# A change to a kernel

A Trainium2 kernel in raw Bass. Each change is traced through the code before it is run; then its result is given, and at the end why.

## The inputs

From the reference program:

~~~python
D_MODEL = 1024
BATCH = 1
SEQ = 512
DEPTH = 2
N_MIXERS = 4
EXPAND = 2
D_INNER = EXPAND * D_MODEL
EPS = 1e-6
SSD_HEAD_DIM = 64
SSD_HEADS = D_INNER // SSD_HEAD_DIM
SSD_GROUPS = 8
SSD_HPG = SSD_HEADS // SSD_GROUPS
SSD_STATE = 128
SSD_CONV = 5
SSD_CHUNK = 128
SSD_CONV_DIM = D_INNER + 2 * SSD_GROUPS * SSD_STATE
SSD_PROJ = D_INNER + SSD_CONV_DIM + 2 * SSD_HEADS
GLA_HEADS = 4
GLA_DK = D_MODEL // 2 // GLA_HEADS
GLA_DV = D_INNER // GLA_HEADS
GLA_RANK = 16
GLA_NORMALIZER = 16.0
GLA_CHUNK = 64
GLA_QK = GLA_HEADS * GLA_DK
GLA_PROJ = 2 * GLA_QK + 2 * D_INNER + 2 * GLA_RANK
HY_ORDER = 2
HY_SHORT = 3
HY_EMB = 33
HY_BANDS = (HY_EMB - 1) // 2
HY_FFN = 64
HY_INNER = 2
HY_FAST_PCT = 0.3
HY_SLOW_PCT = 1.5
HY_TARGET = 1e-2
HY_PROJ = (HY_ORDER + 2) * D_INNER
HY_FILT = 2 * HY_ORDER * D_INNER
ML_HEADS = 4
ML_DH = D_INNER // ML_HEADS
ML_DK = ML_DH // 2
ML_CONV = 5
ML_CHUNK = 64
ML_PROJ = 3 * D_INNER + 4 * ML_HEADS
DEPTH_2 = 1
CONV_CH = D_MODEL // 2
def setup_inputs(seed=0):
    out = dict(first_inputs(seed))
    for name, value in second_inputs(seed + 1).items():
        if name != "x":
            out[name + "_2"] = value
    return out
def setup_inputs(seed=0):
    import zlib
    import numpy as np
    out = dict(_drawn_inputs(seed))
    spreads = {}
    factors = {'ssd_d': 5.594,
     'ssd_gnorm': 3.005,
     'gla_norm': 3.199,
     'gla_b_gate': 8.0,
     'gla_onorm': 6.421,
     'norm_mix_g_2': 6.617,
     'conv_b_2': 4.364,
     'conv_ln_g_2': 7.59,
     'conv_ln_b_2': 8.0,
     'q_norm_g_2': 8.0,
     'kv_norm_g_2': 8.0,
     'norm_xattn_g_2': 8.0,
     'norm_mem_g_2': 8.0,
     'norm_mlp_g_2': 10.12,
     'final_norm_g_2': 7.969}
    for name, (base, spread) in spreads.items():
        noise = np.random.default_rng([zlib.crc32(name.encode()), seed]).standard_normal(out[name].shape)
        drawn = base * np.exp(spread * noise) if base else spread * noise
        out[name] = jnp.asarray(drawn.astype(out[name].dtype))
    for name, factor in factors.items():
        out[name] = (out[name] * factor).astype(out[name].dtype)
    return out
~~~

## The kernel

This version passes the check below. Parts that the changes do not touch are left out, as marked.

~~~python
from concourse import mybir
from contextlib import ExitStack
F32 = mybir.dt.float32
F32R = mybir.dt.float32r
I32 = mybir.dt.int32
ACT = mybir.ActivationFunctionType
ALU = mybir.AluOpType
AX = mybir.AxisListType
P = 128
T = 512
NT = T // P
D = 1024
KT = D // P
# ... lines 14 to 16 left out
SG = 8
SH = 32
HPG = SH // SG
HD = 64
GW = SI // SG
GH = 4
# ... lines 23 to 47 left out
def mm3(pe, out, lh, ll, rh, rl, first, last, skip=False):
# ... lines 49 to 55 left out
def add_units(c, views, tiles, m=P):
    first = len(c.units)
    for v in views:
# ... lines 59 to 62 left out
        c.tiles_before.append(c.tiles_before[-1] + tiles)
# ... lines 64 to 69 left out
    cut = [w[:, n % WS, 0:kt * cols].rearrange("p (k m) -> p k m", k=kt) for w in (c.w_hi, c.w_lo)]
# ... lines 71 to 96 left out
def free_value(c, t):
    return c.bank_free[t % SB], t // SB + 1
# ... lines 99 to 116 left out
def refine_rstd(dve, done, n, r, tmp, sums, width, eps=EPS):
    dve.tensor_scalar(tmp, sums, -0.5 / width, -0.5 * eps, ALU.mult, ALU.add).then_inc(done, 1)
# ... lines 119 to 123 left out
    dve.scalar_tensor_tensor(out=r, in0=tmp, scalar=1.5, in1=r, op0=ALU.add, op1=ALU.mult).then_inc(done, 1)
    dve.wait_ge(done, n + 4)
def square_tile(c, act, m, final, gain=None):
    n = c.squared
    c.squared += 1
    act.wait_ge(*final)
# ... lines 130 to 135 left out
def add_squares(c, pool, accs=None, tiles=KT):
    accs = accs or [c.sumsq]
    for m in range(tiles):
        for acc in accs:
# ... lines 140 to 144 left out
            else:
                pool.wait_ge(c.square_added, n)
                pool.tensor_tensor(acc[:, :], acc[:, :], c.sq[:, n % 2, :], ALU.add).then_inc(c.square_added, 1)
class NextNorm:
    def __init__(self, c, gain, sums=1):
# ... lines 150 to 152 left out
        self.ones = c.norms_summed
        self.squares = c.squares_ahead + KT * sums
# ... lines 155 to 159 left out
def scale_tile(c, act, nx, m, final):
    act.wait_ge(*final)
    act.activation(c.uh[:, m, :], c.h[:, m, :], ACT.Copy, scale=nx.gain(m)).then_inc(c.v_rounded, 1)
# ... lines 163 to 166 left out
def next_products(c, pe, nx):
    stream_products(c, pe, nx.n, lambda j: c.uh[:, j, :], lambda j: c.ul[:, j, :],
                    ready=lambda j: (c.v_rest, nx.v + j + 1))
    pe.wait_ge(c.square_added, nx.squares)
    pe.matmul(c.q[0][:, :], c.ones[:, :], c.sumsq[:, :], start=True, stop=True).then_inc(c.summed, 1)
    stream_products(c, pe, nx.n + 1, lambda j: c.uh[:, j, :], lambda j: c.ul[:, j, :])
def next_rough(c, act, nx):
    for n in (nx.n + 1, nx.n + 2):
        split_hi(c, act, n)
    act.wait_ge(c.summed, nx.ones + 1)
    act.activation(c.rstd, c.q[0][:, :], ACT.Ln, scale=1.0 / D, bias=c.eps[:, 0:1]).then_inc(c.rooted, 1)
    act.wait_ge(c.rooted, 2 * nx.ones + 1)
    act.activation(c.rstd, c.rstd, ACT.Exp, scale=-0.5).then_inc(c.rooted, 1)
    split_hi(c, act, nx.n + 3)
def next_fine(c, dve, nx):
    for n in (nx.n + 1, nx.n + 2):
        split_lo(c, dve, n)
    dve.wait_ge(c.rooted, 2 * nx.ones + 2)
# ... lines 185 to 188 left out
SSD_ROUNDS = SG + 2
SSD_AT = {(g, half): (g + 2, 4 + 3 * half) for g in range(SG) for half in range(2)}
SSD_AT[SG - 2, 1] = (SG + 1, 0)
SSD_OUT = {at: unit for unit, at in SSD_AT.items()}
def ssd_units(c, A):
    w_in, w_out = A["ssd_w_in"][0], A["ssd_w_out"][0]
    kview = lambda c0: w_in[:, c0:c0 + P].rearrange("(k p) m -> p k m", p=P)
    X0, B0, C0 = SI, 2 * SI, 2 * SI + SG * P
# ... lines 197 to 199 left out
    for i in range(NI):
        for k in range(NU):
# ... lines 202 to 205 left out
            elif k in (0, 1) and 0 < i <= SG:
                add_units(c, [kview((i - 1) * GW + k * P)], 1)
            elif k in (2, 3, 5, 6) and i < SG:
# ... lines 209 to 214 left out
def ssd_stage(nc, c, A, plan, gain):
# ... lines 216 to 221 left out
    nx = NextNorm(c, gain)
    with ExitStack() as ctx:
# ... lines 224 to 230 left out
        cum_rows = nc.dram_tensor("ssd_cum_rows", (NT, SG, 2, HPG, P), F32, kind="Internal").ap()
        cum_pairs = nc.dram_tensor("ssd_cum_pairs", (2, SG, 2, 2, T), F32, kind="Internal").ap()
# ... lines 233 to 236 left out
        with ExitStack() as pre:
            pb = lambda n, s, d=F32: pre.enter_context(nc.sbuf_tensor("dt_" + n, s, d))
# ... lines 239 to 241 left out
            squares = pb("squares", [P, D])
# ... lines 243 to 285 left out
            def _(pool):
                pool.memset(c.ones[:, :], 1.0).then_inc(s_zero, 1)
# ... lines 288 to 294 left out
                sel(out=c.ident_r[:, :], in_=c.ones[:, :], compare_op=ALU.is_equal, fill=0.0, base=0,
                    pattern=[[-1, P]], channel_multiplier=1).then_inc(s_const, 1)
                sel(out=c.ge[:, :], in_=c.ones[:, :], compare_op=ALU.is_ge, fill=0.0, base=0,
                    pattern=[[1, P]], channel_multiplier=-1).then_inc(s_const, 1)
                sel(out=c.le[:, :], in_=c.ones[:, :], compare_op=ALU.is_ge, fill=0.0, base=0,
# ... lines 300 to 348 left out
            def _(act):
                act.preload_act_table_set(LN_EXP)
                for t in range(NT):
# ... lines 352 to 354 left out
                    act.activation(squares[:, :], xrow[:, t, :], ACT.Square, accum_out=ssq[:, t:t + 1])\
# ... lines 356 to 376 left out
                act.wait_ge(*free_value(c, dt_tile))
# ... lines 378 to 387 left out
            def _(dve):
# ... lines 389 to 403 left out
                dve.tensor_scalar(s1[:, :], e[:, :], 2.0, None, ALU.add).then_inc(s_v, 1)
# ... lines 405 to 412 left out
                for j, d in enumerate((13, 11, 9, 7, 5, 3)):
                    dve.wait_ge(s_v, 5 + j)
                    dve.scalar_tensor_tensor(out=ser[:, :], in0=ser[:, :], scalar=1.0 / d, in1=s2[:, :],
                                             op0=ALU.add, op1=ALU.mult).then_inc(s_v, 1)
# ... lines 417 to 419 left out
                dve.scalar_tensor_tensor(out=ser[:, :], in0=ser[:, :], scalar=1.0, in1=s1[:, :],
                                         op0=ALU.add, op1=ALU.mult).then_inc(s_d1, 1)
                dve.tensor_scalar(raw[:, :], raw[:, :], 0.0, None, ALU.max).then_inc(s_d1, 1)
                dve.wait_ge(s_d1, 2)
                dve.scalar_tensor_tensor(out=dt[:, :], in0=ser[:, :], scalar=2.0, in1=raw[:, :],
                                         op0=ALU.mult, op1=ALU.add).then_inc(s_d1, 1)
# ... lines 426 to 430 left out
                dve.tensor_tensor_scan(cum[0:32, :], go[0:32, :], la[0:32, :], 0.0, ALU.mult, ALU.add)\
                   .then_inc(s_v, 1)
                dve.tensor_tensor_scan(cum[32:64, ::-1], go[32:64, ::-1], la[32:64, ::-1], 0.0, ALU.mult,
                                       ALU.add).then_inc(s_v, 1)
# ... lines 435 to 470 left out
        squares = mm[:, :, :, :].rearrange("p t h l -> p t (h l)")
        q = c.q
        (s_center, s_tap, s_silu, s_zsilu, s_tx, s_cb, s_xp, s_xw, s_cbm, s_cut,
         s_join, s_decay, s_t2, s_m, s_y, s_con, s_st, s_int, s_ee, s_asm, s_sq, s_nrm,
# ... lines 475 to 480 left out
        G = range(SG)
# ... lines 482 to 485 left out
        for g in range(1, SG):
# ... lines 487 to 490 left out
        def conv_tile(g, j):
            return (2 * g, 2 * g + 1, 2 * SG + g, 3 * SG + g)[j]
# ... lines 493 to 509 left out
        def _(sp):
# ... lines 511 to 528 left out
            for j in range(RING, NT * SG):
                i, k = (j - RING) // NT + 1, (j - RING) % NT + 3
                after.setdefault(unit_from(i, k) + 4, []).append(j)
            for g in range(1, SG):
# ... lines 533 to 544 left out
                    sp.wait_ge(s_cw, 16 * 12)
                    load_steps(n - first - 5)
                if n == first + 9:
                    load_exponents(0)
                for j in after.get(n, ()):
                    if j > 0:
                        load_steps(j)
                    else:
                        load_exponents(-j)
            c.load_gate_weights(sp)
            load_unit(c, sp, end + 3)
        @part.gpsimd
        def _(pool):
            pool.wait_ge(s_go, 3)
            pool.wait_ge(s_ut, KT)
            def complete(g, p):
                base = 6 * g + 3 * p
                for d, a in ((0, slice(P, T)), (1, slice(0, T - P))):
                    pool.wait_ge(s_asm, base + 2 + d)
                    if d:
                        pool.wait_ge(s_fin, base + 1)
                    pool.tensor_tensor(y[:, p, a], y[:, p, a], parts[:, d * (T - P):(d + 1) * (T - P)],
                                       ALU.add).then_inc(s_fin, 1)
                pool.wait_ge(s_fin, base + 2)
                pool.wait_ge(s_zsilu, g + 1)
                pool.tensor_tensor(y[:, p, :], y[:, p, :], zs[:, g % 2, p, :], ALU.mult).then_inc(s_fin, 1)
            def join_steps(i, k):
                for pg, t in JOIN.get((i, k), ()):
                    pool.wait_ge(s_cut, 4 * pg + t + 1)
                    flat_steps = [steps[:, (4 * pg + t) % RING, d, :, :].rearrange("p h l -> p (h l)") for d in range(2)]
                    pool.tensor_tensor(flat_steps[0], flat_steps[0], flat_steps[1], ALU.add).then_inc(s_join, 1)
            for i, k in slots:
# ... lines 577 to 582 stand in the diff
                if k == 7:
                    join_steps(i, k)
                    complete(g, 0)
                if 2 <= k <= 5:
                    t = k - 2
                    pool.wait_ge(s_cbm, 2 * g + 2)
                    n = 4 * g + t
                    ways = [work[:, j, :] for j in (n % 2, 2)]
                    if n >= 2:
                        pool.wait_ge(s_m, n - 1)
                    for d in range(2):
                        if d and n:
                            pool.wait_ge(s_t2, 3 * n)
                        pool.tensor_tensor(ways[d].rearrange("p (h l) -> p h l", h=HPG),
                                           again(cbm[:, d, t * P:(t + 1) * P], HPG),
                                           spread(head(dtc, d, t, g), P), ALU.mult).then_inc(s_t2, 1)
                    pool.wait_ge(s_t2, 3 * n + 2)
                    pool.tensor_tensor(ways[0], ways[0], ways[1], ALU.add).then_inc(s_t2, 1)
                if k < 7:
                    join_steps(i, k)
            c.second_mixer_set_up(pool, [(s_nrm, SG), (s_y, 4 * SG), (s_st, 7 * SG), (s_m, 4 * SG)])
            add_squares(c, pool)
        @part.tensor
        def _(pe):
            def y_intra(g, t):
                pe.wait_ge(s_m, 4 * g + t + 1)
                if t == 0:
                    pe.wait_ge(s_xp, 3 * g + 3)
                    pe.wait_ge(s_xw, 4 * g + 4)
                for p in range(2):
                    for h in range(2):
# ... lines 614 to 631 left out
            def y_inter(g, p, d):
                dst = q[(2, 3, 4, 2)[2 * p + d]]
                if (p, d) == (0, 0):
                    pe.wait_ge(s_st, 7 * g + 7)
                if (p, d) == (1, 0) and g:
                    pe.wait_ge(s_rs, 2 * g - 1)
                if (p, d) == (1, 1):
                    pe.wait_ge(s_asm, 6 * g + 2)
                for t in (range(1, NT) if d == 0 else range(NT - 1)):
                    j = t - 1 if d == 0 else 2 - t
                    a = slice(d * GW + p * P, d * GW + (p + 1) * P)
                    b = slice(t * P, (t + 1) * P)
                    last = pe.matmul(dst[:, b], st[:, j, a], cmat(g)[:, b], start=True, stop=True)
                last.then_inc(s_int, 1)
            for i, k in slots:
                g, f = i - 1, i - 2
                n = unit_in(i, k)
                if n is not None:
                    if (i, k) in SSD_OUT:
                        pe.wait_ge(s_yl, SSD_OUT[i, k][0] + 1)
                        stream_products(c, pe, n, lambda j: yh[:, j, :], lambda j: yl[:, j, :])
                    else:
                        stream_products(c, pe, n, lambda j: c.uh[:, j, :], lambda j: c.ul[:, j, :])
                if (i, k) == (0, 4):
                    pe.wait_ge(s_v, 13)
                    pe.wait_ge(s_h, KT)
                    for j, src in enumerate((dt, la, cum)):
                        for t in range(NT):
                            last = pe.transpose(q[1 + j][:, t * 64:(t + 1) * 64], src[:, t * P:(t + 1) * P],
                                                c.ident[0:64, 0:64])
                    last.then_inc(s_t, 1)
                if (i, k) == (0, 5):
# ... lines 664 to 672 stand in the diff
                if k == 0:
                    pe.wait_ge(s_silu, g + 1)
                    if g == 0:
                        pe.wait_ge(s_v, 17)
                        pe.wait_ge(s_a, 5)
                    if g:
                        pe.wait_ge(s_asm, 6 * g)
                    for t in range(NT):
                        for j in range(2):
                            a = (t % 2) * GW + j * P
                            pe.transpose(q[t // 2][:, a:a + P], xt[:, g % 2, j, t * P:(t + 1) * P],
                                         c.ident[:, :])
                    for t in range(NT):
                        last = pe.transpose(q[2][:, t * P:(t + 1) * P], bct[:, 0, t * P:(t + 1) * P],
                                            c.ident[:, :])
                    last.then_inc(s_tx, 1)
                    for t in range(NT):
                        b = slice(t * P, (t + 1) * P)
                        last = pe.matmul(q[3][:, b], bct[:, 0, b], cmat(g)[:, b], start=True, stop=True)
                    last.then_inc(s_cb, 1)
                if 2 <= k <= 4:
                    contributions(g, k - 2)
                if 3 <= k <= 6:
                    y_intra(g, k - 3)
                if k == 6:
                    for d in range(2):
                        y_inter(g, 0, d)
                    y_inter(g, 1, 0)
                if k == 7:
                    y_inter(g, 1, 1)
            next_products(c, pe, nx)
        @part.scalar
        def _(act):
            act.wait_ge(s_par, 2)
            for i, k in slots:
# ... lines 708 to 735 left out
                if pi == NI - 1 and pk in (4, 7):
                    for j in range(4):
                        final = free_value(c, tile_of(pi, pk) + j)
                        scale_tile(c, act, nx, (pk - 4) // 3 * 4 + j, final)
                        square_tile(c, act, (pk - 4) // 3 * 4 + j, final)
# ... lines 741 to 754 left out
                if k == 1 and f in G:
                    act.wait_ge(s_fin, 6 * f + 6)
                    act.wait_ge(s_y, 4 * f + 4)
                    for p in range(2):
                        act.activation(squares[:, p, :], y[:, p, :], ACT.Square).then_inc(s_sq, 1)
# ... lines 760 to 784 left out
                if k == 7:
                    if i in G:
                        for j in CONV:
                            act.wait_ge(*free_value(c, tile_of(i, j)))
# ... lines 789 to 791 left out
                    if g in G:
                        act.wait_ge(*free_value(c, tile_of(i, 1)))
# ... lines 794 to 798 left out
        def _(dve):
# ... lines 800 to 802 left out
            def close(i, k, j):
# ... lines 804 to 806 left out
                if f:
                    dve.wait_ge(*free_value(c, tile_of(*SSD_AT[f - 1, half]) + j))
                dve.tensor_tensor(c.h[:, m, :], c.h[:, m, :], bank(c, t)[:, :], ALU.add)\
                   .then_inc(c.bank_free[t % SB], 1)
            def assemble(g, p):
# ... lines 812 to 820 left out
                dve.scalar_tensor_tensor(out=y[:, p, :], in0=xt[:, g % 2, p, :], scalar=par[:, col:col + 1],
                                         in1=q[p][:, :], op0=ALU.mult, op1=ALU.add).then_inc(s_asm, 1)
# ... lines 823 to 826 left out
            for i, k in slots:
                g, f = i - 1, i - 2
                pi, pk = before(i, k)
                if (pi, pk) in plan and pk in CONV:
# ... lines 831 to 834 left out
                    for tp, last in ((0, 0), (1, 0), (3, 0), (4, 1)):
                        o = tp - 2
                        a, b = max(0, -o), T - max(0, o)
                        ins = dve.scalar_tensor_tensor(out=dst[:, a:b], in0=src[:, a + o:b + o],
                                                       scalar=tap(tp, ct), in1=dst[:, a:b], op0=ALU.mult,
                                                       op1=ALU.add)
# ... lines 841 to 858 left out
                if (pi, pk) in SSD_OUT:
                    of, half = SSD_OUT[pi, pk]
                    for j in range(1, 4):
                        close(pi, pk, j)
                        if of == SG - 1:
                            scale_rest(c, dve, nx, half * 4 + j - 1)
                    if of == SG - 1:
# ... lines 866 to 917 left out
                if 3 <= k <= 5 and g in G:
# ... lines 919 to 924 left out
                    else:
# ... lines 926 to 931 left out
                        dve.tensor_tensor(st[:, j, :], st[:, j, :], q[2 + j % 2][:, :], ALU.add)\
# ... lines 933 to 938 left out
GLA_OUT = {(f + 1, 10 + j): (f, 2 * j, 2) for f in (0, 1, 3) for j in range(4)}
GLA_OUT.update({(3, 10 + j): (2, j, 1) for j in range(4)})
GLA_OUT.update({(4, 0): (2, 4, 2), (4, 1): (2, 6, 1), (4, 2): (2, 7, 1)})
GLA_Z = {(i, k): j for i in range(GH) for j, k in enumerate((6, 7, 9, 11) if i == 0 else (6, 7, 8, 9))}
def gla_units(c, A):
    w_in, w_out = A["gla_w_in"][0], A["gla_w_out"][0]
    QK = GH * P
# ... lines 946 to 948 left out
    for i in range(GH + 1):
        for k in range(NU):
            if (i, k) in GLA_OUT:
                f, m, tiles = GLA_OUT[i, k]
                a = m * P
                add_units(c, [w_out[f * GV:(f + 1) * GV, a:a + tiles * P].rearrange("(k p) m -> p k m", p=P)], tiles)
            elif i < GH and (k < 6 or (i, k) in GLA_Z):
# ... lines 956 to 963 left out
def gla_stage(nc, c, A, plan, gain, gains):
    par, at = c.par, c.at
    w_in = A["gla_w_in"][0]
    QK = GH * P
    NU = GLA_SLOTS
    slots = [(i, k) for i in range(GH + 1) for k in range(NU)] + [(GH + 1, 0)]
    first = c.next_unit
    c.next_unit = end = first + 1 + len(plan)
    nx = NextNorm(c, gains, sums=2)
    STEPS = [(0, 0), (1, NT - 1), (0, 1), (1, NT - 2), (0, 2), (1, NT - 3)]
    with ExitStack() as ctx:
# ... lines 975 to 977 left out
        wg = sb("w_gates", [32, 2, GH * P])
# ... lines 979 to 999 left out
        (s_zero, s_gate, s_act, s_lg, s_cen, s_small, s_e, s_kc, s_qc, s_g, s_hi, s_lo, s_att, s_kt, s_kth, s_ktl,
         s_am, s_ath, s_atl, s_vt, s_vth, s_vtl, s_con, s_cs, s_st, s_sth, s_stl, s_in, s_sq, s_rs, s_on,
# ... lines 1002 to 1008 left out
        G = range(GH)
# ... lines 1010 to 1015 left out
        def out_tile(f, m):
            at_ = next(at for at, (e, m0, n) in GLA_OUT.items() if e == f and m0 <= m < m0 + n)
            return tile_of(*at_) + m - GLA_OUT[at_][1]
        def y_cut(f, half):
            if f == GH - 1:
# ... lines 1021 to 1048 left out
        def _(pe):
# ... lines 1050 to 1068 left out
            for i, k in slots:
# ... lines 1070 to 1090 left out
                if k == 0:
                    if g:
                        pe.wait_ge(s_on, 4 * g)
                    else:
                        pe.wait_ge(*free_value(c, c.tiles_before[first]))
# ... lines 1096 to 1100 left out
                if 3 <= k <= 6:
                    j = k - 3
                    pe.wait_ge(*free_value(c, tile_of(g, 2 + j)))
# ... lines 1104 to 1132 left out
                        mm3(pe, q[t][:, :], ath[:, b], atl[:, b], vh[:, t, :], vl[:, t, :], True, False,
                            skip=True)
                if 8 <= k <= 13:
                    if k < 13:
                        contribution(g, k - 7)
                    inter(g, k - 8)
            stream_products(c, pe, nx.n, lambda j: c.uh[:, j, :], lambda j: c.ul[:, j, :],
                            ready=lambda j: (c.v_rest, nx.v + j + 1))
            pe.wait_ge(s_both, 1)
            pe.matmul(q[0][:, :], c.ones[:, :], c.sumsq[:, :], start=True, stop=True)
            pe.matmul(q[1][:, :], c.ones[:, :], ks[:, :], start=True, stop=True).then_inc(c.summed, 1)
            stream_products(c, pe, nx.n + 1, lambda j: c.uh[:, j, :], lambda j: c.ul[:, j, :])
        @part.scalar
        def _(act):
            def silu(g):
                for j in range(4):
                    act.wait_ge(*free_value(c, tile_of(g, z_slot(g, j))))
                act.activation(zs[:, :, :], zs[:, :, :], ACT.Silu).then_inc(s_z, 1)
                act.preload_act_table_set(LN_EXP)
            def round_y(f, half):
                a = slice(2 * half, 2 * half + 2)
                act.wait_ge(s_y, 4 * f + 2 * half + 2)
                if 0 < f < GH - 1 and not half:
                    act.wait_ge(c.tile_done, c.tiles_before[plan[f, 13] + 1])
                act.activation(y_cut(f, half)[0][:, :, :], zs[:, a, :], ACT.Copy).then_inc(s_yh, 1)
            for n in range(first, first + 2):
                split_hi(c, act, n)
            for i, k in slots:
                g, f = i, i - 1
                pi, pk = before(i, k)
                if unit_in(i, k) is not None:
                    split_hi(c, act, unit_in(i, k) + 2)
# ... lines 1165 to 1172 stand in the diff
                    act.wait_ge(s_in, 6 * f + 6)
                    for t in range(NT):
                        if f or t:
                            act.wait_ge(s_sq, 4 * f + t)
                        act.activation(con[:, :], q[t][:, :], ACT.Square, accum_out=ssq[:, t:t + 1])\
                           .then_inc(s_sq, 1)
                    act.wait_ge(s_sq, 4 * f + 4)
                    act.activation(rstd[:, :], ssq[:, :], ACT.Ln, scale=1.0 / GV, bias=c.eps[:, 0:1])\
                       .then_inc(s_rs, 1)
                    act.wait_ge(s_rs, 2 * f + 1)
                    act.activation(rstd[:, :], rstd[:, :], ACT.Exp, scale=-0.5).then_inc(s_rs, 1)
                    if f == 0:
                        silu(f)
                if k == 1 and g in G:
                    act.wait_ge(s_gate, g + 1)
                    if g:
                        act.wait_ge(s_kt, g)
                    for d in range(2):
                        b = par[:, at["gla_b_gate"] + 4 * d + g:at["gla_b_gate"] + 4 * d + g + 1]
                        act.activation(em[:, d, :], q[d][:, :], ACT.Abs, bias=b).then_inc(s_act, 1)
                        act.wait_ge(s_act, 6 * g + 3 * d + 1)
                        act.activation(em[:, d, :], em[:, d, :], ACT.Exp, scale=-1.0).then_inc(s_act, 1)
                        act.wait_ge(s_act, 6 * g + 3 * d + 2)
                        act.activation(em[:, d, :], em[:, d, :], ACT.Ln, bias=1.0).then_inc(s_act, 1)
                if k == 2 and g in G:
                    act.wait_ge(s_cen, 5 * g + 5)
                    act.activation(ep[:, :, :], lg[:, :, :], ACT.Exp, scale=1.0 / 16).then_inc(s_e, 1)
                    act.activation(em[:, :, :], lg[:, :, :], ACT.Exp, scale=-1.0 / 16).then_inc(s_e, 1)
                    for b in (mid, tot, dif):
                        act.activation(b[:, :, :], b[:, :, :], ACT.Exp, scale=1.0 / 16).then_inc(s_e, 1)
                    act.wait_ge(s_g, 4 * g + 4)
                    if g:
# ... lines 1205 to 1207 left out
                if i == GH and k in (1, 2):
# ... lines 1209 to 1222 left out
                if k in (5, 6) and f in G and i < GH:
# ... lines 1224 to 1238 left out
                if k == (10 if g == GH - 1 else 11) and 0 < g < GH:
# ... lines 1240 to 1242 left out
            act.wait_ge(c.summed, nx.ones + 1)
# ... lines 1244 to 1246 left out
            act.wait_ge(c.rooted, 2 * nx.ones + 1)
# ... lines 1248 to 1252 left out
        def _(dve):
# ... lines 1254 to 1265 left out
            for i, k in slots:
# ... lines 1267 to 1291 left out
                if (pi, pk) in GLA_OUT:
                    e, m0, tiles = GLA_OUT[pi, pk]
                    for m in range(m0, m0 + tiles):
                        t = out_tile(e, m)
                        dve.wait_ge(c.tile_done, t + 1)
                        if e:
                            dve.wait_ge(*free_value(c, out_tile(e - 1, m)))
                        dve.tensor_tensor(c.h[:, m, :], c.h[:, m, :], bank(c, t)[:, :], ALU.add)\
                           .then_inc(c.bank_free[t % SB], 1)
                        if e == GH - 1 and m > m0:
                            scale_rest(c, dve, nx, m - 1)
                    if e == GH - 1:
# ... lines 1304 to 1321 left out
                if k == 1 and g in G:
# ... lines 1323 to 1326 left out
                    for d in range(2):
                        b = par[:, at["gla_b_gate"] + 4 * d + g:at["gla_b_gate"] + 4 * d + g + 1]
                        dve.wait_ge(s_act, 6 * g + 3 * d + 3)
                        dve.tensor_scalar(lg[:, d, :], q[d][:, :], b, 0.0, ALU.add, ALU.min).then_inc(s_lg, 1)
# ... lines 1331 to 1334 left out
                        dve.tensor_tensor_scan(v(lg[:, d, :]), v(go[:, d, :]), v(lg[:, d, :]), 0.0, ALU.mult,
                                               ALU.add).then_inc(s_lg, 1)
# ... lines 1337 to 1353 left out
                if k == 2 and g in G:
                    dve.wait_ge(s_e, 5 * g + 5)
                    dve.wait_ge(*free_value(c, tile_of(g, 0)))
                    dve.wait_ge(*free_value(c, tile_of(g, 1)))
# ... lines 1358 to 1367 left out
                if i == GH and k in (1, 2):
# ... lines 1369 to 1375 left out
                if k == 5 and g in G:
# ... lines 1377 to 1388 left out
                    if f in G:
                        dve.wait_ge(s_sq, 4 * f + 4)
                    dve.tensor_tensor(con[:, :], att[:, 0, :], att[:, 1, :], ALU.add).then_inc(s_am, 1)
# ... lines 1392 to 1394 left out
                if k in (5, 6) and f in G and i < GH:
                    rest_y(f, k - 5)
                if 8 <= k <= 13 and g in G:
# ... lines 1398 to 1403 left out
                    else:
                        dve.scalar_tensor_tensor(out=st[:, d, :], in0=st[:, d, :], scalar=tot[:, d, t:t + 1],
                                                 in1=con[:, :], op0=ALU.mult, op1=ALU.add).then_inc(s_st, 1)
# ... lines 1407 to 1412 left out
            dve.wait_ge(c.square_added, nx.squares)
            dve.scalar_tensor_tensor(out=ks[:, :], in0=c.sumsq[:, :], scalar=EPS, in1=qs[:, :], op0=ALU.mult,
                                     op1=ALU.add).then_inc(s_both, 1)
            for n in (nx.n + 1, nx.n + 2):
                split_lo(c, dve, n)
            dve.wait_ge(c.rooted, 2 * nx.ones + 2)
# ... lines 1419 to 1474 left out
def mix_project_stage(nc, c, A, cqh, cql, ckh, ckl, tbl, ks, z):
    par, at, q = c.par, c.at, c.q
    fine = c.refinements
    with ExitStack() as pre:
        pb = lambda n, s, d=F32: pre.enter_context(nc.sbuf_tensor("mixp_" + n, s, d))
        sem = stage_semaphores(nc, "mixp_")
        lat = pb("latent", [P, 5, T])
        sq = pb("squares", [P, 5, T])
# ... lines 1483 to 1496 left out
        (s_p, s_sq, s_sum, s_rs, s_ln, s_lh, s_ll, s_tb, s_j, s_kh, s_kl, s_ta, s_jn) = (sem(n) for n in (
# ... lines 1498 to 1503 left out
        def _(sp):
            sp.wait_ge(c.tile_done, c.tiles_before[n0 - 3])
            sp.dma_start(posi[:, :], A["positions_2"][0:1, :].broadcast_to([P, T])).then_inc(s_p, 16)
            sp.dma_start(cst[:, :], A["rope_rows"]).then_inc(s_p, 16)
            for n in range(n0, n0 + N + 2):
                load_unit(c, sp, n)
        @part.gpsimd
        def _(pool):
            pool.memset(z[:, :, 0:PAD], 0.0).then_inc(s_jn, 1)
            pool.memset(join[:, :], 0.0).then_inc(s_jn, 1)
            for e, k0 in enumerate((64, 96)):
                pool.wait_ge(s_jn, 2 + e)
                pool.affine_select(out=join[:, :].rearrange("k (a b) -> k a b", a=4),
                                   in_=join[:, :].rearrange("k (a b) -> k a b", a=4),
                                   compare_op=ALU.not_equal, fill=1.0, base=-k0,
                                   pattern=[[0, 4], [-1, 32]], channel_multiplier=1).then_inc(s_jn, 1)
            pool.wait_ge(c.refined, fine)
            for m in range(KT):
                pool.tensor_tensor(c.h[:, m, :], c.h[:, m, :], c.sumsq[:, :], ALU.mult).then_inc(s_first, 1)
            for e in range(CT):
                pool.wait_ge(s_sig, e + 1)
                pool.tensor_tensor(z[:, e, PAD:], lin[:, e % 2, :], sig[:, e % 2, :], ALU.mult).then_inc(s_z, 1)
        @part.tensor
        def _(pe):
            for k in range(N + 1):
                if k < N:
                    stream_products(c, pe, n0 + k, lambda j: c.uh[:, j, :], lambda j: c.ul[:, j, :])
                if k in (4, 6):
                    e = (k - 4) // 2
                    pe.wait_ge(s_sq, (3, 5)[e])
                    for j in (range(3), range(3, 5))[e]:
# ... lines 1535 to 1541 stand in the diff
        @part.scalar
        def _(act):
            for n in range(n0, n0 + 2):
                split_hi(c, act, n)
            for k in range(N + 1):
                t = tile(k - 1) if k else None
                if 1 <= k <= 5:
                    act.wait_ge(*free_value(c, t))
                    act.activation(sq[:, k - 1, :], lat[:, k - 1, :], ACT.Square).then_inc(s_sq, 1)
                if k < N:
                    split_hi(c, act, n0 + k + 2)
                if k in (5, 7):
                    e = (k - 5) // 2
                    act.wait_ge(s_sum, e + 1)
                    act.activation(rs[:, e, :], q[e][:, :], ACT.Ln, scale=1.0 / (QL, KL)[e],
                                   bias=c.eps[:, 0:1]).then_inc(s_rs, 1)
                    act.wait_ge(s_rs, 2 * e + 1)
                    act.activation(rs[:, e, :], rs[:, e, :], ACT.Exp, scale=-0.5).then_inc(s_rs, 1)
                    act.wait_ge(s_ln, (3, 5)[e])
                    if e == 0:
                        act.activation(cqh[:, :, :], lat[:, 0:3, :], ACT.Copy).then_inc(s_lh, 1)
                    else:
                        act.activation(ckh[:, :, :], lat[:, 3:5, :], ACT.Copy).then_inc(s_lh, 1)
                if k == 5:
                    act.wait_ge(s_tb, 11)
# ... lines 1567 to 1573 stand in the diff
                    e = (k - 8) // 2
                    act.wait_ge(*free_value(c, t))
                    act.activation(sig[:, e % 2, :], sig[:, e % 2, :], ACT.Sigmoid).then_inc(s_sig, 1)
        @part.vector
        def _(dve):
            for n in range(n0, n0 + 2):
                split_lo(c, dve, n)
            TWO_PI = (6.28125, 0.0019350051879882812, 3.0199159819567e-07)
            for k in range(N + 1):
                t = tile(k - 1) if k else None
                if 1 <= k <= 5:
                    dve.wait_ge(c.tile_done, t + 1)
                    dve.tensor_tensor(lat[:, k - 1, :], bank(c, t)[:, :], c.rstd, ALU.mult)\
                       .then_inc(c.bank_free[t % SB], 1)
                if k < N:
                    split_lo(c, dve, n0 + k + 2)
                if k == 1:
                    dve.wait_ge(s_p, 32)
                    dve.tensor_copy(ang[:, :], posi[:, :]).then_inc(s_tb, 1)
                    dve.wait_ge(s_tb, 1)
                    dve.tensor_scalar(ang[:, :], ang[:, :], cst[:, 0:1], None, ALU.mult).then_inc(s_tb, 1)
                    dve.wait_ge(s_tb, 2)
                    dve.tensor_scalar(trn[:, :], ang[:, :], 1.0 / 6.283185307179586, 12582912.0, ALU.mult,
                                      ALU.add).then_inc(s_tb, 1)
                if k == 2:
                    dve.wait_ge(s_tb, 3)
                    dve.tensor_scalar(trn[:, :], trn[:, :], -12582912.0, None, ALU.add).then_inc(s_tb, 1)
                    for j, part in enumerate(TWO_PI):
                        dve.wait_ge(s_tb, 4 + j)
                        dve.scalar_tensor_tensor(out=ang[:, :], in0=trn[:, :], scalar=-part, in1=ang[:, :],
                                                 op0=ALU.mult, op1=ALU.add).then_inc(s_tb, 1)
                if k == 3:
                    dve.wait_ge(s_tb, 7)
                    dve.tensor_scalar(ang[:, :], ang[:, :], cst[:, 1:2], None, ALU.add).then_inc(s_tb, 1)
                    dve.wait_ge(s_tb, 8)
                    dve.tensor_scalar(trn[:, :], ang[:, :], 3.14159265, -6.283185307179586, ALU.is_gt,
                                      ALU.mult).then_inc(s_tb, 1)
                    dve.wait_ge(s_tb, 9)
                    dve.tensor_tensor(ang[:, :], ang[:, :], trn[:, :], ALU.add).then_inc(s_tb, 1)
                    dve.wait_ge(s_tb, 10)
                    dve.tensor_scalar(ang[:, :], ang[:, :], 3.1415925, -3.1415925, ALU.min, ALU.max)\
                       .then_inc(s_tb, 1)
                if k in (5, 7):
                    e = (k - 5) // 2
                    dve.wait_ge(s_rs, 2 * e + 2)
                    refine_rstd(dve, s_fine, 4 * e, rs[:, e, :], trn[:, :], q[e][:, :], (QL, KL)[e])
                    for j in (range(3), range(3, 5))[e]:
                        g = at["q_norm_g_2"] + j if e == 0 else at["kv_norm_g_2"] + j - 3
                        dve.scalar_tensor_tensor(out=lat[:, j, :], in0=lat[:, j, :], scalar=par[:, g:g + 1],
                                                 in1=rs[:, e, :], op0=ALU.mult, op1=ALU.mult)\
                           .then_inc(s_ln, 1)
                    dve.wait_ge(s_lh, e + 1)
                    lo, hi, src = ((cql, cqh, lat[:, 0:3, :]), (ckl, ckh, lat[:, 3:5, :]))[e]
                    dve.tensor_tensor(lo[:, :, :], src, hi[:, :, :].bitcast(F32), ALU.subtract)\
                       .then_inc(s_ll, 1)
                if k == 6:
                    dve.wait_ge(s_ta, 1)
                    dve.tensor_scalar(tbl[:, :], tbl[:, :], cst[:, 2:3], None, ALU.mult).then_inc(s_tb, 1)
                    dve.wait_ge(s_tb, 12)
                    dve.wait_ge(c.tile_done, t + 1)
                    dve.tensor_tensor(krt[:, :], bank(c, t)[:, :], tbl[:, :], ALU.mult)\
                       .then_inc(c.bank_free[t % SB], 1)
                    dve.wait_ge(*free_value(c, t))
                    dve.tensor_tensor(krt[:, :], krt[:, :], c.rstd, ALU.mult).then_inc(s_tb, 1)
                    dve.tensor_scalar(tbl[:, :], tbl[:, :], float(QN + QR) ** -0.5, None, ALU.mult)\
                       .then_inc(s_tb, 1)
                if k == 8:
                    dve.wait_ge(s_kh, 1)
                    dve.tensor_copy(ks[64:P, 1, :], q[2][64:P, :]).then_inc(s_kl, 1)
                if k >= 7:
                    e = (k - 7) // 2
                    dve.wait_ge(c.tile_done, t + 1)
                    if e >= 2:
                        dve.wait_ge(s_z, e - 1)
                    dst = lin if k % 2 else sig
                    dve.tensor_tensor(dst[:, e % 2, :], bank(c, t)[:, :], c.rstd, ALU.mult)\
                       .then_inc(c.bank_free[t % SB], 1)
                if 9 <= k:
                    for n in (2 * k - 18, 2 * k - 17):
                        w, b = at["conv_w_2"] + CT * n, at["conv_b_2"]
                        if n == 0:
                            dve.wait_ge(s_jn, 1)
                            dve.wait_ge(s_z, 1)
                            dve.tensor_scalar(q[4][:, :], z[:, 0, 0:T], par[:, w:w + 1], par[:, b:b + 1],
                                              ALU.mult, ALU.add).then_inc(s_tap, 1)
                        else:
                            dve.wait_ge(s_tap, n)
                            dve.scalar_tensor_tensor(out=q[4][:, :], in0=z[:, 0, n:n + T],
                                                     scalar=par[:, w:w + 1], in1=q[4][:, :], op0=ALU.mult,
                                                     op1=ALU.add).then_inc(s_tap, 1)
    return part
def mix_attention_stage(nc, c, A, cqh, cql, ckh, ckl, tbl, ks, z, gates, acc):
    par, at, q = c.par, c.at, c.q
    LAST = CT - 1
    taps = [(m, k) for m in range(LAST) for k in range(CW)][12:]
    with ExitStack() as ctx:
        sb = lambda n, s, d=F32: ctx.enter_context(nc.sbuf_tensor("att_" + n, s, d))
        sem = stage_semaphores(nc, "att_")
        prod = sb("tap_products", [P, 2, T])
        v = sb("v", [P, NT, MH * QN])
        second = sb("queries", [P, T])
# ... lines 1675 to 1700 left out
        def _(pool):
# ... lines 1702 to 1705 left out
            for e in range(1, CW):
# ... lines 1707 to 1709 left out
                pool.tensor_tensor(acc[:, LAST, :], acc[:, LAST, :], prod[:, e % 2, :], ALU.add)\
                    .then_inc(s_add, 1)
        @part.tensor
        def _(pe):
# ... lines 1714 to 1726 left out
            def scores(h):
                pe.wait_ge(*free_value(c, tile(query(h))))
                pe.wait_ge(*free_value(c, tile(key(h))))
# ... lines 1730 to 1749 left out
            def outputs(h):
                pe.wait_ge(s_pt, 3 * h + 3)
                if h == 0:
                    for t in range(tile(values(0)), tile(values(0)) + 4):
                        pe.wait_ge(*free_value(c, t))
# ... lines 1755 to 1787 left out
        def _(act):
# ... lines 1789 to 1814 left out
            def sigmoids(pairs):
                for p in pairs:
                    act.wait_ge(*free_value(c, tile(gate(2 * p))))
                    act.wait_ge(*free_value(c, tile(gate(2 * p + 1))))
# ... lines 1819 to 1861 left out
        def _(dve):
            done = [0]
            def conv(n):
                for m, k in taps[done[0]:done[0] + n]:
# ... lines 1866 to 1873 left out
                    if k == 0:
                        dve.wait_ge(c.conv_gated, m + 1)
                        dve.tensor_scalar(dst, src, par[:, w:w + 1], par[:, b:b + 1], ALU.mult, ALU.add)\
                           .then_inc(s_tap, 1)
                    else:
                        dve.scalar_tensor_tensor(out=dst, in0=src, scalar=par[:, w:w + 1], in1=q[4][:, :],
                                                 op0=ALU.mult, op1=ALU.add).then_inc(s_tap, 1)
# ... lines 1881 to 1943 left out
def merge_stage(nc, c, A, gates, acc, memh, meml, first_gain, gain):
    par, at, q = c.par, c.at, c.q
    with ExitStack() as ctx:
# ... lines 1947 to 1952 left out
        s_mean, s_cen, s_sq, s_var, s_rs, s_fine, s_n, s_si, s_chi, s_clo, s_hi, s_lo, s_add = (sem(n) for n in (
# ... lines 1954 to 1965 left out
        nx = NextNorm(c, gain)
# ... lines 1967 to 1976 left out
        def _(pe):
# ... lines 1978 to 1980 left out
            for m in range(CT):
                last = pe.matmul(q[0][:, :], c.ones[:, :], acc[:, m, :], start=m == 0, stop=m == CT - 1)
            last.then_inc(s_mean, 1)
            for k in range(N):
# ... lines 1985 to 1993 left out
                if k == 0:
                    for m in range(CT):
                        pe.wait_ge(s_sq, m + 1)
                        last = pe.matmul(q[1][:, :], c.ones[:, :], sq[:, m, :], start=m == 0, stop=m == CT - 1)
# ... lines 1998 to 2009 left out
        def _(act):
# ... lines 2011 to 2013 left out
            for k in range(N + 1):
                if k < N:
                    split_hi(c, act, n0 + k + 2)
                if k == 0:
                    for m in range(CT):
                        act.wait_ge(s_cen, m + 1)
                        act.activation(sq[:, m, :], acc[:, m, :], ACT.Square).then_inc(s_sq, 1)
# ... lines 2021 to 2055 left out
                if k > 8:
                    scale_tile(c, act, nx, k - 9, free_value(c, tile(k - 1)))
                    square_tile(c, act, k - 9, free_value(c, tile(k - 1)))
# ... lines 2059 to 2064 left out
        def _(pool):
            for m in range(KT):
                pool.wait_ge(*free_value(c, tile(m // 2) + m % 2))
                pool.wait_ge(*free_value(c, tile(4 + m // 2) + m % 2))
                pool.tensor_tensor(gates[:, m, :], gates[:, m, :], gates[:, KT + m, :], ALU.add)\
# ... lines 2070 to 2072 left out
        def _(dve):
            for n in range(n0, n0 + 2):
                split_lo(c, dve, n)
            for k in range(N + 1):
                if k < N:
                    split_lo(c, dve, n0 + k + 2)
                if k == 0:
                    dve.wait_ge(s_mean, 1)
                    for m in range(CT):
                        dve.scalar_tensor_tensor(out=acc[:, m, :], in0=q[0][:, :], scalar=-1.0 / CC,
                                                 in1=acc[:, m, :], op0=ALU.mult, op1=ALU.add)\
# ... lines 2084 to 2093 left out
                if k == 1:
                    dve.wait_ge(s_rs, 2)
                    dve.wait_ge(s_sq, CT)
# ... lines 2097 to 2125 left out
                if k > 8:
                    t, m = tile(k - 1), k - 9
                    dve.wait_ge(c.tile_done, t + 1)
                    dve.scalar_tensor_tensor(out=c.h[:, m, :], in0=c.h[:, m, :], scalar=first_gain(m),
                                             in1=bank(c, t)[:, :], op0=ALU.mult, op1=ALU.add)\
# ... lines 2131 to 2155 left out
def cross_stage(nc, c, A, memh, meml, gain):
# ... lines 2157 to 2159 left out
    with ExitStack() as ctx:
# ... lines 2161 to 2175 left out
        nx = NextNorm(c, gain)
# ... lines 2177 to 2186 left out
        def _(pe):
# ... lines 2188 to 2192 left out
            def scores(h):
                pe.wait_ge(*free_value(c, tile(query[h])))
                pe.wait_ge(*free_value(c, tile(key[h])))
# ... lines 2196 to 2210 left out
            def turn_v(h):
                pe.wait_ge(*free_value(c, tile(value[h])))
# ... lines 2213 to 2278 left out
        def _(act):
# ... lines 2280 to 2338 left out
            for k in range(1, 5):
                split_hi(c, act, out + k + 2)
                for m in (2 * k - 2, 2 * k - 1):
                    scale_tile(c, act, nx, m, free_value(c, tile(out) + m))
                    square_tile(c, act, m, free_value(c, tile(out) + m))
            next_rough(c, act, nx)
        @part.vector
        def _(dve):
# ... lines 2347 to 2415 left out
            for k in range(1, 5):
                split_lo(c, dve, out + k + 2)
                for j in range(2):
# ... lines 2419 to 2421 left out
                    dve.tensor_tensor(c.h[:, m, :], c.h[:, m, :], bank(c, t)[:, :], ALU.add)\
# ... lines 2423 to 2428 left out
def mlp_stage(nc, c, A, out, gain):
# ... lines 2430 to 2433 left out
    with ExitStack() as ctx:
# ... lines 2435 to 2439 left out
        s_sq, s_hi, s_lo = sem("squares"), sem("rounded"), sem("rest")
# ... lines 2441 to 2448 left out
        squares = c.squares_ahead + KT - 1
# ... lines 2450 to 2461 left out
        def _(pe):
# ... lines 2463 to 2470 left out
            def token_sums(src, first):
                for t in range(NT):
                    last = pe.matmul(c.q[4][:, t:t + 1], src[:, t * P:(t + 1) * P], c.ones[:, 0:1],
# ... lines 2474 to 2486 left out
            pe.wait_ge(c.square_added, squares)
            token_sums(c.sumsq, True)
            pe.wait_ge(c.square_ready, squares + 1)
            token_sums(c.sq[:, squares % 2, :], False).then_inc(s_tok, 1)
            to_rows(KT - 1)
        @part.scalar
        def _(act):
            for n in range(n0, n0 + 2):
                split_hi(c, act, n)
            for k in range(N + 1):
                if k < N:
                    split_hi(c, act, n0 + k + 2)
                if k and (k - 1) // KT % 2 == 0:
# ... lines 2500 to 2502 left out
                    act.wait_ge(*free_value(c, t))
                    if e >= 2:
                        act.wait_ge(s_lo, e - 1)
                    act.activation(sq[:, m % 2, :], r_[:, m % 2, :], ACT.Square).then_inc(s_sq, 1)
                    act.wait_ge(s_sq, e + 1)
# ... lines 2508 to 2510 left out
                if k > LAST:
                    square_tile(c, act, k - 1 - LAST, free_value(c, tile(k - 1)))
# ... lines 2513 to 2526 left out
        def _(pool):
            add_squares(c, pool, tiles=KT - 1)
        @part.vector
        def _(dve):
            for n in range(n0, n0 + 2):
                split_lo(c, dve, n)
            for k in range(N + 1):
                if k and (k - 1) // KT % 2 == 0:
# ... lines 2535 to 2538 left out
                    if e >= 2:
                        dve.wait_ge(s_sq, e - 1)
# ... lines 2541 to 2547 left out
                elif k:
# ... lines 2549 to 2552 left out
                    if k > 2 * KT:
                        dve.wait_ge(*free_value(c, tile(k - 1 - 2 * KT)))
                    dve.tensor_tensor(c.h[:, m, :], c.h[:, m, :], bank(c, t)[:, :], ALU.add)\
                       .then_inc(c.bank_free[t % SB], 1)
                    if k > LAST:
                        dve.wait_ge(*free_value(c, t))
# ... lines 2559 to 2568 left out
def build(nc, A, out):
# ... lines 2570 to 2572 left out
    with ExitStack() as ctx:
        sb = lambda n, s, d=F32: ctx.enter_context(nc.sbuf_tensor(n, s, d))
        sem = lambda n: ctx.enter_context(nc.semaphore(n))
# ... lines 2576 to 2590 left out
        c.ones, c.ident = sb("ones", [P, P]), sb("ident", [P, P])
# ... lines 2592 to 2742 left out
~~~

## The check

Each version is built for the chip and then run in the instruction-level simulator with its race detector on. The run must end, and the outputs must be finite and agree with the reference within bounds. A version can fail by a data race, a semaphore race, a deadlock, NaN or inf, wrong values, a read of memory that it has not written, or a refusal by the build. The simulator fills memory that was never written with NaN and refuses most reads of bytes that still belong to an earlier tile. The race detector takes semaphore waits and drains, with what follows from them, as order. Queue order serves between TensorE's matmuls and transposes, except in the row-tile case below; on another engine it does not order a compute instruction's write after an earlier compute instruction's read, whatever the distance. It also counts as data races, when nothing orders them, two engines on one PSUM bank and 32-partition quadrant, reads included; two matmuls from different row tiles of one tiling mode into one bank and quadrant; and two Pool instructions in which different Q7 cores both read or both write the same 16 partitions, the cores being counted from each operand's start partition. A wait on an engine's compute instruction covers its earlier compute instructions. Most reads of SBUF or PSUM bytes last written under another tensor's name are refused, padding included.

## Change 1, to the kernel above

~~~diff
--- before.py
+++ after.py
@@ -577,6 +577,10 @@
                 g = i - 1
                 if k == 0 and i - 2 in G:
                     complete(i - 2, 1)
+                if k == 1 and 0 <= i - 2 < SG - 1:
+                    pool.wait_ge(s_sq, 3 * (i - 2) + 2)
+                    pool.tensor_tensor(squares[:, 0, :], squares[:, 0, :], squares[:, 1, :], ALU.add)\
+                        .then_inc(s_sq, 1)
                 if g not in G:
                     join_steps(i, k)
                     continue
@@ -664,9 +668,10 @@
                     pe.wait_ge(s_v, 15)
                     pe.matmul(q[0][:, 0:NT * 64], c.ones[:, :], flat(lac), start=True, stop=True).then_inc(s_t, 1)
                 if k == 1 and f in G:
-                    pe.wait_ge(s_sq, 2 * f + 2)
-                    for p in range(2):
-                        last = pe.matmul(q[4][:, :], c.ones[:, :], squares[:, p, :], start=p == 0, stop=p == 1)
+                    tiles = 1 if f < SG - 1 else 2
+                    pe.wait_ge(s_sq, 3 * f + (3 if tiles == 1 else 2))
+                    for p in range(tiles):
+                        last = pe.matmul(q[4][:, :], c.ones[:, :], squares[:, p, :], start=p == 0, stop=p == tiles - 1)
                     last.then_inc(s_nrm, 1)
                 if g not in G:
                     continue
@@ -1165,8 +1170,9 @@
                 if GLA_OUT.get((pi, pk), (0,))[0] == GH - 1:
                     _, m0, tiles = GLA_OUT[pi, pk]
                     for m in range(m0, m0 + tiles):
+                        scale_tile(c, act, nx, m, free_value(c, out_tile(GH - 1, m)))
+                    for m in range(m0, m0 + tiles):
                         final = free_value(c, out_tile(GH - 1, m))
-                        scale_tile(c, act, nx, m, final)
                         square_tile(c, act, m, final)
                         square_tile(c, act, m, final, gain)
                 if k == 0 and f in G:
@@ -1535,7 +1541,7 @@
                         last = pe.matmul(q[e][:, :], c.ones[:, :], sq[:, j, :], start=j in (0, 3),
                                          stop=j in (2, 4))
                     last.then_inc(s_sum, 1)
-                if k == 7:
+                if k == 8:
                     pe.wait_ge(s_tb, 13)
                     pe.wait_ge(s_jn, 4)
                     pe.matmul(q[2][:, :], join[:, :], krt[:, :], start=True, stop=True).then_inc(s_j, 1)
@@ -1567,7 +1573,7 @@
                     act.wait_ge(s_first, KT)
                     act.activation(tbl[:, :], ang[:, :], ACT.Sin).then_inc(s_ta, 1)
                     act.preload_act_table_set(LN_EXP)
-                if k == 8:
+                if k == 9:
                     act.wait_ge(s_j, 1)
                     act.activation(ks[64:P, 0, :], q[2][64:P, :], ACT.Copy).then_inc(s_kh, 1)
                 if k >= 8 and k % 2 == 0:
~~~

### Trace

1. The hunks in order.
 - Hunk 1, SSD pool: at k == 1, for f = i-2 in 0..6, waits s_sq at 3f+2, adds squares[:,1,:] into squares[:,0,:], increments s_sq.
 - Hunk 2, SSD tensor: one product into q[4] for f < 7, two for f = 7; s_sq thresholds become 3f+3, or 3f+2 for f = 7.
 - Hunk 3, GLA scalar: all scale_tile calls of a unit precede its square_tile calls.
 - Hunk 4, mix_project tensor: the join product into q[2] moves from k == 7 to k == 8 (s_j).
 - Hunk 5, mix_project scalar: the copy q[2] to ks[64:P,0,:] moves from k == 8 to k == 9 (s_kh).

2. SSD s_sq count. ScalarE gives two increments per f (`act.activation(squares[:, p, :], ...).then_inc(s_sq, 1)` for p in 0, 1).
 - f = 0: ScalarE reaches 2, pool waits 2 and makes 3, TensorE waits 3.
 - f = 3: 9 before, 11 after ScalarE, 12 after pool, wait 12.
 - f = 6: 18, 20, 21, wait 21.
 - f = 7: 21, 23, and the pool skips it (0 <= f < 7); TensorE waits 23.
 The numbers agree.

3. Can the two incrementing engines mix on s_sq? ScalarE's squares for f+1 wait `s_fin` at 6(f+1)+6. Pool raises that in complete(f+1, 1) at the next round's k == 0, after its own add for f in program order. A wait on an engine's compute instruction covers its earlier compute instructions, so pool's increment for f precedes ScalarE's for f+1. No mixed count appears.

4. Operands of the new add: squares is a view of mm in SBUF, both inputs and the output have the same 128 partitions, and no PSUM operand is given to the pool. Each Q7 core handles its own 16 partitions of it. Numerically, ones times the sum of two tiles equals the accumulated two products apart from rounding. The order pool read/write after ScalarE write is the s_sq wait; TensorE read after pool write is 3f+3. Some of the later writers of mm and of the other s_nrm users stand in lines left out (760 to 784 and the vector parts). If they wait on s_nrm, TensorE's read now follows the pool's add and covers it. That part cannot be closed from the printed lines.

5. Could the new pool wait stall? At (i, 1) it needs ScalarE's squares, which wait s_fin 6f+6 and s_y 4f+4. The former comes from complete(f, 1) at k == 0 of the same round, earlier on the pool. The latter comes from y_intra(f, 3) at slot (i-1, 6). Both lie before. ScalarE lines 741 to 754 ahead of the squares are left out, so any further wait there is unseen. Nothing printed closes a cycle.

6. GLA hoist. Units of the last head have two tiles: (4,10) gives m = 0, 1 and (4,13) gives m = 6, 7. ScalarE now does scale(0), scale(1), square(0) twice, square(1) twice. The wait for tile 1's final value comes sooner. VectorE's path is: add m0, add m0+1, then scale_rest(m0). The printed add waits are c.tile_done and the earlier head's free_value, not any square. scale_rest needs v_rounded, whose order by m is unchanged. Squares keep their sequence m, m, m+1, m+1, so c.squared numbering and add_squares parity hold. No cycle here.

7. mix_project, TensorE side. At k = 8 it streams unit n0+8, then waits s_tb at 13 and s_jn at 4. s_tb: 1 to 11 come from k = 1 to 3, 12 and 13 from VectorE at k = 6. The conditions are met once VectorE passes k == 6, so s_j can reach 1.

8. mix_project, ScalarE against VectorE. Does the consumer of s_kh move too? The VectorE text is unchanged:
 `if k == 8: dve.wait_ge(s_kh, 1)` followed by the copy of q[2] to ks[64:P,1,:]. This stands before `if k >= 7:`, whose body waits c.tile_done, writes `dst` and increments c.bank_free.
 ScalarE at k = 8 first does split_hi(n0+10), skips `if k in (5, 7)`, `if k == 5` and now `if k == 9`, then enters `if k >= 8 and k % 2 == 0`: `act.wait_ge(*free_value(c, t))` with t = tile(7).
 Who makes that value? free_value(t) is bank_free[t % SB] at t // SB + 1, and tile(7)'s evacuation is `dve.tensor_tensor(dst[:, e % 2, :], bank(c, t)[:, :], c.rstd, ...)` at VectorE's k = 8, with e = 0 and dst = sig. VectorE sits at its s_kh wait before that line.

9. Is there another source for either value? s_kh has one incrementing instruction, ScalarE's copy at k == 9, behind the k == 8 sigmoid wait on ScalarE's strict FIFO queue. In bank_free, the k = 7 evacuation serves tile(6), written to lin, which is another bank's count; the bank of tile(7) otherwise holds the value of its predecessor SB tiles earlier, one too low. The threshold is what makes sig[:,0,:] safe to read, so it can be met only by the k = 8 evacuation. No other printed instruction evacuates these projection banks.

10. The cycle: ScalarE (k = 8) waits for bank_free of tile(7); that needs VectorE (k = 8) past s_kh >= 1; that needs ScalarE's copy at k = 9. Before the change the copy stood at ScalarE's k == 8, ahead of the sigmoid wait, and VectorE could continue. TensorE reaching s_j = 1 does not help, since ScalarE never gets to its s_j wait. The loop over k extends past 9, as N covers five latents, one rotary unit and eight conv units, so the copy would exist but is unreachable.

11. Other accesses of the moved lines: q[2] is written at k = 8 instead of 7, and its readers wait on s_j and s_kh. No fresh race is shown, and it is moot once the engines stop.

12. Weighing. The stall in step 10 holds on every schedule. The SSD change has only unseen neighbours as risk, with its printed counts consistent, and the GLA reorder closes. The forecast is that the run stops in mix_project with ScalarE and VectorE waiting on each other; a fault in the unseen SSD lines would be met earlier but has no printed support.

Verdict before the run: it deadlocks (chance of passing: 2 in 100).

### Result

The version deadlocked.

~~~text
DeadlockException: Deadlock detected!
simulate(): machine quiescent with 52 timeline(s) still parked — deadlock:
  core 0 I-11894: parked on SemWait { wait: SyncWait { sync_type: semaphore, id: 114, ant_name: Some("bank_free1"), wait_mode: sem_ge_imm, wait_value: Some(65), wait_reg: None }, receive_overhead_ns: 8 }
  core 0 I-1311: parked on SemWait { wait: SyncWait { sync_type: semaphore, id: 223, ant_name: Some("mixp_sigmoids"), wait_mode: sem_ge_imm, wait_value: Some(1), wait_reg: None }, receive_overhead_ns: 35 }
  core 0 I-15098: parked on SemWait { wait: SyncWait { sync_type: semaphore, id: 235, ant_name: Some("mixp_key_copied"), wait_mode: sem_ge_imm, wait_value: Some(1), wait_reg: None }, receive_overhead_ns: 7 }
[cut]
~~~

## Trying a fix

Steps 8 to 10 found it. `mixp_key_copied` at 1 is VectorE's `s_kh` wait; `bank_free1` at 65 fits ScalarE's tile(7) wait; `mixp_sigmoids` at 1 is the pool's consequent wait. The list is cut. VectorE's consumer must move to k == 9 too.

~~~diff
--- before.py
+++ after.py
@@ -1644,5 +1644,5 @@
                     dve.tensor_scalar(tbl[:, :], tbl[:, :], float(QN + QR) ** -0.5, None, ALU.mult)\
                        .then_inc(s_tb, 1)
-                if k == 8:
+                if k == 9:
                     dve.wait_ge(s_kh, 1)
                     dve.tensor_copy(ks[64:P, 1, :], q[2][64:P, :]).then_inc(s_kl, 1)
~~~

VectorE at k = 8 now evacuates tile(7) without waiting for `s_kh`, so ScalarE passes its sigmoid and reaches the copy at k = 9. TensorE's join product at k = 8 needs only `s_tb` and `s_jn` counts raised earlier. No count or operand changes, and q[2] keeps its `s_kh` order. The remaining risk is a left-out reader of `ks` or q[2], or a race in the SSD or GLA hunks; both seem small. Chance of passing: 88 in 100.

The patched version passed the check.

The run confirms the repair: moving VectorE's wait and copy to `k == 9` cures the fault, and all five hunks of the change stay. It gives up nothing of the change; the second copy out of `q[2]` moves one trip later, as the product and first copy did. The try's "must" is too strong: the `s_kh` wait only has to stand behind VectorE's evacuation of tile(7), so the block left at `k == 8` but placed after the `if k >= 7:` body would break the same cycle (not run). That no other wait stands in the way between the trips rests on the pass, since the bodies of `split_hi`, `split_lo` and `stream_products` are left out. The SSD and GLA hunks were not tested alone, and the patched version was not run on a chip.

## Why change 1 failed

The deciding rule is from the code: a wait must not stand, on its own queue, ahead of the instruction that its signaller needs first. Before the change, ScalarE's copy stood at `k == 8` ahead of its sigmoid wait, so VectorE could pass `s_kh` and evacuate. The Trainium skill's PSUM page ("Engine vs sequencer instructions") says the ScalarE and VectorE queues are strict FIFO, so a chip would hang too (not run).

The trace in hindsight. The forecast of a deadlock was right. Step 8 decided it, step 9 ruled out another source, and step 10 closed the cycle. The last sentence of step 9 is too wide: VectorE's lines under `1 <= k <= 5` and `k == 6` also evacuate projection banks and raise `c.bank_free[t % SB]`, but for earlier tiles, so its conclusion stands. Step 7 holds on a recount: `s_tb` gets 3, 4 and 4 increments at k = 1, 2 and 3, making 11, and three more at k = 6, so the wait at 13 can be met.

Step 10 relied on the unprinted `N` and `CT` for "eight conv units", an inference. Step 4 left later users of `mm` open, and step 5 left ScalarE's earlier waits open. The patched version keeps the SSD and GLA edits and passed, so the check found no fault in those doubts; that says nothing about the chip.

To carry over. When a producing instruction is moved later on its engine's queue, within a trip of a loop or to a later one, check that no consumer's wait on another engine stands ahead of work that the producer's engine must wait for before it reaches the new position.
